# A change to a kernel

A Trainium2 kernel in Tile for eight cores. Each change is traced through the code before it is run; then its result is given, and at the end why.

## The inputs

From the reference program:

~~~python
D_MODEL = 2048
BATCH = 1
SEQ = 512
DEPTH = 1
P_DIM = 256
CHUNK = 64
MIX_WIDTH = D_MODEL
MLSTM_WIDTH = MIX_WIDTH // 2
MLSTM_HEADS = 8
MLSTM_HEAD_DIM = MLSTM_WIDTH // MLSTM_HEADS
QK_CONV = 4
POOL_WIDTH = MIX_WIDTH - MLSTM_WIDTH
POOL_WINDOWS = (2, 4, 8, 16)
POOL_GROUPS = len(POOL_WINDOWS)
POOL_GROUP_WIDTH = POOL_WIDTH // POOL_GROUPS
D_FF = 4 * D_MODEL
IN_COLS = 4 * MLSTM_WIDTH + 2 * MLSTM_HEADS + POOL_WIDTH
SPLITS = [MLSTM_WIDTH, 2 * MLSTM_WIDTH, 3 * MLSTM_WIDTH, 4 * MLSTM_WIDTH,
          4 * MLSTM_WIDTH + MLSTM_HEADS, 4 * MLSTM_WIDTH + 2 * MLSTM_HEADS]
EPS = 1e-6
kernel_name = "hybrid_mlstm_pool_stream_block"
_drawn_inputs = setup_float32
def setup_float32(seed: int = 0) -> dict:
    key = jax.random.key(0)
    ks = jax.random.split(key, 24)
    H = MLSTM_HEADS
    nrm = lambda k, shape, s: jax.random.normal(k, shape, jnp.float32) * s
    gain = lambda k, shape: 1.0 + 0.05 * jax.random.normal(k, shape, jnp.float32)
    f_bias = jnp.linspace(3.0, 6.0, H, dtype=jnp.float32)
    b_gates = jnp.concatenate([
        nrm(ks[3], (DEPTH, H), 0.1),
        f_bias[None, :] + nrm(ks[4], (DEPTH, H), 0.1)], axis=-1)
    return {
        "x": nrm(ks[0], (BATCH, SEQ, D_MODEL), 1.0),
        "p": nrm(ks[1], (DEPTH, BATCH, SEQ, P_DIM), 1.0),
        "w_in": nrm(ks[2], (DEPTH, D_MODEL, IN_COLS), D_MODEL ** -0.5),
        "b_gates": b_gates,
        "w_qk_conv": nrm(ks[5], (DEPTH, QK_CONV, 2 * MLSTM_WIDTH), QK_CONV ** -0.5),
        "g_mlstm": gain(ks[6], (DEPTH, MLSTM_WIDTH)),
        "w_pool": nrm(ks[7], (DEPTH, POOL_GROUPS, POOL_GROUP_WIDTH, POOL_GROUP_WIDTH), POOL_GROUP_WIDTH ** -0.5),
        "pool_scale": gain(ks[8], (DEPTH, POOL_WIDTH)),
        "w_out": nrm(ks[9], (DEPTH, MIX_WIDTH, D_MODEL), MIX_WIDTH ** -0.5),
        "g_mix_pre": gain(ks[10], (DEPTH, D_MODEL)),
        "g_mix_post": gain(ks[11], (DEPTH, D_MODEL)),
        "w_ff1": nrm(ks[12], (DEPTH, D_MODEL, D_FF), D_MODEL ** -0.5),
        "w_ff2": nrm(ks[13], (DEPTH, D_FF, D_MODEL), D_FF ** -0.5),
        "g_ff_pre": gain(ks[14], (DEPTH, D_MODEL)),
        "g_ff_post": gain(ks[15], (DEPTH, D_MODEL)),
        "w_ple_proj": nrm(ks[16], (DEPTH, P_DIM, D_MODEL), P_DIM ** -0.5),
        "w_ple_gate": nrm(ks[17], (DEPTH, D_MODEL, D_MODEL), D_MODEL ** -0.5),
        "g_ple_gate": gain(ks[18], (DEPTH, D_MODEL)),
        "g_ple_post": gain(ks[19], (DEPTH, D_MODEL)),
    }
def setup_float32(seed=0):
    import zlib
    import numpy as np
    out = dict(_drawn_inputs(seed))
    spreads = {}
    factors = {'g_mlstm': 3.085, 'g_ple_gate': 5.804}
    for name, (base, spread) in spreads.items():
        noise = np.random.default_rng([zlib.crc32(name.encode()), seed]).standard_normal(out[name].shape)
        drawn = base * np.exp(spread * noise) if base else spread * noise
        out[name] = __import__('jax').numpy.asarray(drawn.astype(out[name].dtype))
    for name, factor in factors.items():
        out[name] = (out[name] * factor).astype(out[name].dtype)
    return out
def setup_inputs():
    return {k: jnp.asarray(v).astype(jnp.bfloat16) for k, v in setup_float32(0).items()}
~~~

## The kernel

This version passes the check below.

~~~python
import numpy as np
import ml_dtypes
import concourse.bass as bass
import concourse.tile as tile
from concourse import mybir
BF = mybir.dt.bfloat16
F32 = mybir.dt.float32
ACT = mybir.ActivationFunctionType
ALU = mybir.AluOpType
ALL8 = ("core_a", "core_b", "hbm")
EPS = 1e-6
D = 2048
GRP = [list(range(8))]
KORD = [kt for f in range(2) for kt in range(16) if (kt % 4) // 2 == f]
WINDOWS = (2, 4, 8, 16)
def input_shard_spec():
    return {
        "w_ff1": (None, None, ALL8),
        "w_ff2": (None, ALL8, None),
    }
def const_f32():
    i = np.arange(128)
    ident = np.eye(128, dtype=np.float32)
    tri = np.concatenate([(i[:, None] <= i[None, :]).astype(np.float32), np.ones((128, 128), np.float32)], 1)
    grp = ((i[:, None] % 32) == (i[None, :] % 32)).astype(np.float32) / D
    return np.concatenate([ident, tri, grp], 1)
def const_bf():
    i = np.arange(128)
    ident = np.eye(128, dtype=np.float32)
    mask = np.where(i[:, None] <= i[None, :], 0.0, -1e30).astype(np.float32)
    j = np.arange(32)
    sel = [((j[None, :] // 16 == t) & (j[None, :] % 16 == i[:, None] % 16)).astype(np.float32) for t in range(2)]
    return np.concatenate([ident, mask] + sel, 1).astype(ml_dtypes.bfloat16)
def pool_table():
    i = np.arange(128)
    tabs = []
    for c in range(8):
        w = WINDOWS[c // 2]
        d = i[None, :] - i[:, None]
        band = ((d >= 0) & (d < w)).astype(np.float64)
        eye = np.eye(128)
        first = band / np.minimum(i + 1, w)[None, :] - eye
        diag = band / w - eye
        off = ((d + 128 >= 0) & (d + 128 < w)).astype(np.float64) / w
        tabs.append(np.concatenate([first, diag, off], 1))
    return np.concatenate(tabs, 0).astype(ml_dtypes.bfloat16)
def kernel(tc, ins, outs):
    nc = tc.nc
    out = outs[0]
    pid = nc.partition_id()
    PE, V, S, G, SP = nc.tensor, nc.vector, nc.scalar, nc.gpsimd, nc.sync
    cf_d = nc.inline_tensor(const_f32(), name="cf_tab")
    cb_d = nc.inline_tensor(const_bf(), name="cb_tab")
    pt_d = nc.inline_tensor(pool_table(), name="pool_tab")
    x2 = ins["x"][0]
    p2 = ins["p"][0, 0]
    w_in = ins["w_in"][0].rearrange("(kt p) c -> p kt c", p=128)
    w_out = ins["w_out"][0]
    w_ff1 = ins["w_ff1"][0].rearrange("(kt p) c -> p kt c", p=128)
    w_ff2 = ins["w_ff2"][0].rearrange("(kt p) c -> p kt c", p=128)
    w_gate = ins["w_ple_gate"][0].rearrange("(kt p) c -> p kt c", p=128)
    w_pp = ins["w_ple_proj"][0].rearrange("(kt p) c -> p kt c", p=128)
    S.preload_act_table_set("natural_log_exp_and_others")
    with (
        tc.sbuf_pool(name="fix", bufs=1) as fix,
        tc.sbuf_pool(name="reg", bufs=1) as reg,
        tc.sbuf_pool(name="wrk", bufs=2) as wrk,
        tc.sbuf_pool(name="snd", bufs=3) as sndp,
        tc.psum_pool(name="mm", bufs=4) as mmp,
        tc.psum_pool(name="tp", bufs=2) as tpp,
        tc.psum_pool(name="sm", bufs=2) as smp,
    ):
        def mm(name):
            return mmp.tile([128, 512], F32, name=name, tag="mm")
        def sm(shape, name):
            return smp.tile(shape, F32, name=name, tag="sm")
        KB = 1024
        xt = [reg.tile([128, D], BF, name=f"x{i}", offset=4 * KB * i) for i in range(4)]
        xnT = [reg.tile([128, 16, 256], BF, name=f"xnT{h}", offset=16 * KB + 8 * KB * h) for h in range(2)]
        wqk = reg.tile([128, 16, 256], BF, name="wqk", offset=32 * KB)
        wnat = reg.tile([128, 16, 400], BF, name="wnat", offset=40 * KB)
        junk = reg.tile([128, D], BF, name="junk", offset=40 * KB + 12800)
        FT0 = 40 * KB + 12800 + 4096
        wpp = reg.tile([128, 2, D], BF, name="wpp", offset=FT0)
        WO0 = FT0 + 8 * KB
        wop = reg.tile([128, 2, D], BF, name="wop", offset=WO0)
        F10 = WO0 + 8 * KB
        wf1 = reg.tile([128, 16, 1024], BF, name="wf1", offset=F10)
        cf = fix.tile([128, 512], F32, name="cf")
        cb = fix.tile([128, 320], BF, name="cb")
        rows = fix.tile([48, 128], BF, name="rows")
        rows2 = fix.tile([16, 128], BF, name="rows2")
        bg = fix.tile([128, 16], BF, name="bg")
        gml = fix.tile([128, 128], BF, name="gml")
        ptab = fix.tile([128, 3, 128], BF, name="ptab")
        wpl = fix.tile([128, 256], BF, name="wpl")
        woh = fix.tile([128, D], BF, name="woh")
        xo = [fix.tile([128, 512], BF, name=f"xo{h}") for h in range(2)]
        po = [fix.tile([32, 256], BF, name=f"po{h}") for h in range(2)]
        gbc = {g: fix.tile([128, 512], BF, name="bc_" + g) for g in ("g_mix_post", "g_ff_post", "g_ple_post")}
        V.memset(rows2[:], 0.0)
        for lt in range(4):
            SP.dma_start(out=xt[lt][:], in_=x2[128 * lt:128 * lt + 128, :])
        S.dma_start(out=cb[:], in_=cb_d[:, :])
        S.dma_start(out=rows[0:16, :], in_=ins["g_mix_pre"][0].rearrange("(r c) -> r c", c=128))
        S.dma_start(out=rows[16:32, :], in_=ins["g_ff_pre"][0].rearrange("(r c) -> r c", c=128))
        S.dma_start(out=rows[32:48, :], in_=ins["g_ple_gate"][0].rearrange("(r c) -> r c", c=128))
        G.dma_start(out=cf[:], in_=cf_d[:, :])
        for j in range(2):
            SP.dma_start(out=wqk[:, :, 128 * j:128 * j + 128], in_=w_in[:, :, bass.ds(pid * 128 + 1024 * j, 128)])
        G.dma_start(out=rows2[0:4, :], in_=ins["w_qk_conv"][0][:, bass.ds(pid * 128, 128)])
        G.dma_start(out=rows2[4:8, :], in_=ins["w_qk_conv"][0][:, bass.ds(pid * 128 + 1024, 128)])
        G.dma_start(
            out=rows2[8:10, :],
            in_=ins["pool_scale"][0].rearrange("(r c) -> r c", c=128)[bass.ds((pid // 2) * 2, 2), :],
        )
        G.dma_start(out=bg[:], in_=ins["b_gates"][0:1, :].to_broadcast([128, 16]))
        G.dma_start(out=gml[:], in_=ins["g_mlstm"][0:1, bass.ds(pid * 128, 128)].to_broadcast([128, 128]))
        G.dma_start(out=ptab[:], in_=pt_d[bass.ds(pid * 128, 128), :].rearrange("p (a b) -> p a b", a=3))
        G.dma_start(out=wpl[:], in_=ins["w_pool"][0].rearrange("g c d -> (g c) d")[bass.ds(pid * 128, 128), :])
        for h in range(2):
            for n in range(4):
                G.dma_start(out=xo[h][32 * n:32 * n + 32, :], in_=x2[bass.ds(pid * 32 + 256 * h, 32), 512 * n:512 * n + 512])
            G.dma_start(out=po[h][:], in_=p2[bass.ds(pid * 32 + 256 * h, 32), :])
        for gname in gbc:
            for n in range(4):
                G.dma_start(out=gbc[gname][32 * n:32 * n + 32, :], in_=ins[gname][0:1, 512 * n:512 * n + 512].to_broadcast([32, 512]))
        SP.dma_start(out=wnat[:, :, 0:128], in_=w_in[:, :, bass.ds(pid * 128 + 2048, 128)])
        SP.dma_start(out=wnat[:, :, 128:144], in_=w_in[:, :, 4096:4112])
        SP.dma_start(out=wnat[:, :, 144:272], in_=w_in[:, :, bass.ds(pid * 128 + 4112, 128)])
        SP.dma_start(out=wnat[:, :, 272:400], in_=w_in[:, :, bass.ds(pid * 128 + 3072, 128)])
        SP.dma_start(out=wop[:], in_=w_out[bass.ds((pid // 2) * 256 + 1024, 256), :].rearrange("(k p) c -> p k c", p=128))
        SP.dma_start(out=woh[:], in_=w_out[bass.ds(pid * 128, 128), :])
        SP.dma_start(out=wpp[:], in_=w_pp)
        for q in range(4):
            SP.dma_start(out=wf1[:, 4 * q:4 * q + 4, :], in_=w_ff1[:, 4 * q:4 * q + 4, :])
        identb, maskb = cb[:, 0:128], cb[:, 128:256]
        sel = [cb[:, 256:288], cb[:, 288:320]]
        identf, trif, grpf = cf[:, 0:128], cf[:, 128:384], cf[:, 384:512]
        onesq = fix.tile([128, 128], F32, name="onesq")
        V.memset(onesq[:], 1.0)
        epst = fix.tile([128, 1], F32, name="epst")
        V.memset(epst[:], EPS)
        gT = fix.tile([128, 48], F32, name="gT")
        gT2 = fix.tile([128, 16], F32, name="gT2")
        def cols1():
            gps = tpp.tile([128, 48], BF, name="gps", tag="tp")
            PE.transpose(gps[:], rows[:], cb[0:48, 0:48])
            V.tensor_copy(gT[:], gps[:])
        def cols2():
            gps = tpp.tile([128, 16], BF, name="gps2", tag="tp")
            PE.transpose(gps[:], rows2[:], cb[0:16, 0:16])
            V.tensor_copy(gT2[:], gps[:])
        def rsqrt_col(dst, src, scale):
            S.activation(dst, src, ACT.Ln, bias=epst[:], scale=scale)
            S.activation(dst, dst, ACT.Exp, scale=-0.5)
        xss = fix.tile([128, 4], F32, name="xss")
        xrs = fix.tile([128, 4], F32, name="xrs")
        xng = fix.tile([128, 4], F32, name="xng")
        RB = [wrk.tile([128, 256], F32, name=f"RB{h}", tag="rl") for h in range(2)]
        def x_tr(lt, b, eng):
            h, l2 = lt // 2, lt % 2
            tp = tpp.tile([128, 8, 128], BF, name="xtp", tag="tp")
            for k in range(8):
                PE.transpose(tp[:, k, :], xt[lt][:, (8 * b + k) * 128:(8 * b + k) * 128 + 128], identb)
            dst = xnT[h][:, 8 * b:8 * b + 8, l2 * 128:l2 * 128 + 128]
            if eng is V:
                V.tensor_tensor(dst, tp[:], gT[:, 8 * b:8 * b + 8].unsqueeze(2).to_broadcast([128, 8, 128]), ALU.mult)
            else:
                for k in range(8):
                    S.activation(dst[:, k, :], tp[:, k, :], ACT.Copy, scale=gT[:, 8 * b + k:8 * b + k + 1])
        def x_sq(lt):
            S.activation(junk[:], xt[lt][:], ACT.Square, accum_out=xss[:, lt:lt + 1])
        def x_rstd(h):
            c = slice(2 * h, 2 * h + 2)
            rsqrt_col(xrs[:, c], xss[:, c], 1.0 / D)
            G.tensor_scalar(xng[:, c], xrs[:, c], -1.0, None, ALU.mult)
        def x_diag(h):
            dg = wrk.tile([128, 2, 128], F32, name="dg", bufs=1)
            for l2 in range(2):
                V.tensor_scalar(dg[:, l2, :], identf, xrs[:, 2 * h + l2:2 * h + l2 + 1], None, ALU.mult)
            return dg
        def x_bcast(h, dg):
            ps = sm([128, 256], "rbp")
            PE.matmul(ps[:], lhsT=onesq[:], rhs=dg[:].rearrange("p a b -> p (a b)"), start=True, stop=True)
            S.activation(RB[h][:], ps[:], ACT.Copy)
        qkr = fix.tile([128, 2, 3 + 512], F32, name="qkr")
        V.memset(qkr[:, :, 0:3], 0.0)
        qkT = fix.tile([128, 2, 512], BF, name="qkT")
        v1 = fix.tile([128, 4, 129], BF, name="v1")
        V.memset(v1[:, :, 128:129], 1.0)
        un = fix.tile([128, 4, 128], BF, name="un")
        acol = fix.tile([128, 4], F32, name="acol")
        carry = fix.tile([1, 2], F32, name="carry")
        Wp = fix.tile([128, D], BF, name="Wp")
        r1 = [fix.tile([128, 4, 2, 512], BF, name=f"rcv{h}") for h in range(2)]
        hna = [fix.tile([128, 8, 512], BF, name=f"hna{h}") for h in range(2)]
        go = [wrk.tile([128, 2, 128], F32, name=f"go{h}", bufs=1) for h in range(2)]
        gcol = [wrk.tile([128, 2, 2], F32, name=f"gcol{h}", bufs=1) for h in range(2)]
        def qk_mm(h, j):
            qk = mm("qk")
            for kt in range(16):
                PE.matmul(qk[:, 0:256], lhsT=wqk[:, kt, 128 * j:128 * j + 128], rhs=xnT[h][:, kt, :],
                          start=(kt == 0), stop=(kt == 15))
            return qk
        def conv_a(h, j, qk):
            c0 = 256 * h
            V.tensor_tensor(qkr[:, j, 3 + c0:3 + c0 + 256], qk[:, 0:256], RB[h][:], ALU.mult)
            zs = wrk.tile([128, 2, 256], F32, name="zs", tag="zs")
            z, sg = zs[:, 0, :], zs[:, 1, :]
            w0 = 4 * j
            V.tensor_scalar(z, qkr[:, j, c0 + 3:c0 + 259], gT2[:, w0 + 3:w0 + 4], None, ALU.mult)
            for k in range(3):
                V.scalar_tensor_tensor(z, qkr[:, j, c0 + k:c0 + k + 256], gT2[:, w0 + k:w0 + k + 1], z, ALU.mult, ALU.add)
            S.activation(sg, z, ACT.Exp, scale=-1.0)
            G.tensor_scalar(sg, sg, 1e18, 1.0, ALU.min, ALU.add)
            return h, j, z, sg
        def conv_b(h, j, z, sg):
            S.activation(sg, sg, ACT.Ln)
            S.activation(sg, sg, ACT.Exp, scale=-1.0)
            G.tensor_tensor(qkT[:, j, 256 * h:256 * h + 256], z, sg, ALU.mult)
        def vg_mm(lt):
            h, l2 = lt // 2, lt % 2
            pn = mm("pn")
            for kt in range(16):
                PE.matmul(pn[:, 0:144], lhsT=xnT[h][:, kt, 128 * l2:128 * l2 + 128], rhs=wnat[:, kt, 0:144],
                          start=(kt == 0), stop=(kt == 15))
            return pn
        def gates(h, pns):
            gt = wrk.tile([128, 2, 16], F32, name="gt")
            for l2 in range(2):
                V.scalar_tensor_tensor(gt[:, l2, :], pns[l2][:, 128:144], xrs[:, 2 * h + l2:2 * h + l2 + 1], bg[:], ALU.mult, ALU.add)
            V.tensor_copy(gcol[h][:, :, 1:2], gt[:, :, bass.ds(pid + 8, 1)])
            V.tensor_copy(gcol[h][:, :, 0:1], gt[:, :, bass.ds(pid, 1)])
            ax = wrk.tile([128, 2], F32, name="ax")
            lf = wrk.tile([128, 2], F32, name="lf")
            S.activation(ax[:], gcol[h][:, :, 1], ACT.Abs)
            S.activation(ax[:], ax[:], ACT.Exp, scale=-1.0)
            S.activation(ax[:], ax[:], ACT.Ln, bias=1.0)
            for l2 in range(2):
                lt = 2 * h + l2
                S.activation(v1[:, lt, 0:128], pns[l2][:, 0:128], ACT.Copy, scale=xrs[:, lt:lt + 1])
            V.scalar_tensor_tensor(lf[:], gcol[h][:, :, 1], 0.0, ax[:], ALU.min, ALU.subtract)
            return lf
        def uo_mm(lt):
            h, l2 = lt // 2, lt % 2
            pn = mm("pn")
            for kt in range(16):
                PE.matmul(pn[:, 0:256], lhsT=xnT[h][:, kt, 128 * l2:128 * l2 + 128], rhs=wnat[:, kt, 144:400],
                          start=(kt == 0), stop=(kt == 15))
            return pn
        def uo_post(lt, pn):
            h, l2 = lt // 2, lt % 2
            V.tensor_scalar(un[:, lt, :], pn[:, 0:128], xrs[:, lt:lt + 1], None, ALU.mult)
            g = go[h][:, l2, :]
            S.activation(g, pn[:, 128:256], ACT.Exp, scale=xng[:, lt:lt + 1])
            G.tensor_scalar(g, g, 1e18, 1.0, ALU.min, ALU.add)
            S.activation(g, g, ACT.Ln)
            S.activation(g, g, ACT.Exp, scale=-1.0)
            G.tensor_tensor(g, g, gml[:], ALU.mult)
        hT = [fix.tile([128, 2, 8, 16], BF, name=f"hT{h}") for h in range(2)]
        pT = [fix.tile([128, 2, 8, 16], BF, name=f"pT{h}") for h in range(2)]
        def perm_dst(t, l2):
            return t[:, :, 4 * l2:4 * l2 + 4, :].rearrange("p t s i -> p s t i")
        Mbs, Pts, nms, expms, hhs = [None] * 2, [None] * 2, [None] * 4, [None] * 2, [None] * 4
        def gate_rows(h, lf):
            rp = sm([1, 512], "rp")
            PE.matmul(rp[:, 0:256], lhsT=lf[:, 0:1], rhs=trif[:, 0:256], start=True, stop=False)
            PE.matmul(rp[:, 128:256], lhsT=lf[:, 1:2], rhs=trif[:, 0:128], start=False, stop=True)
            for l2 in range(2):
                PE.matmul(rp[:, 256 + 128 * l2:384 + 128 * l2], lhsT=gcol[h][:, l2, 0:1], rhs=identf, start=True, stop=True)
            brow = wrk.tile([1, 256], F32, name="brow", bufs=1)
            Mrow = wrk.tile([1, 256], F32, name="Mrow", bufs=1)
            V.tensor_scalar(brow[:], rp[:, 0:256], 0.0 if h == 0 else carry[:, 0:1], None, ALU.add)
            ar = wrk.tile([1, 256], F32, name="ar", bufs=1)
            V.tensor_tensor(ar[:], rp[:, 256:512], brow[:], ALU.subtract)
            V.tensor_tensor_scan(Mrow[:], ar[:], ar[:], 0.0 if h == 0 else carry[:, 1:2], ALU.max, ALU.max)
            nM = wrk.tile([1, 256], F32, name="nM", bufs=1)
            V.tensor_scalar(nM[:], Mrow[:], -1.0, None, ALU.mult)
            bm = wrk.tile([1, 256], F32, name="bm", bufs=1)
            V.tensor_tensor(bm[:], brow[:], Mrow[:], ALU.add)
            if h == 0:
                V.tensor_copy(carry[:, 0:1], brow[:, 255:256])
                V.tensor_copy(carry[:, 1:2], Mrow[:, 255:256])
            return ar, nM, bm
        def gate_cols(h, ar, nM, bm):
            cp = sm([128, 4], "cp")
            for l2 in range(2):
                PE.matmul(cp[:, l2:l2 + 1], lhsT=ar[:, 128 * l2:128 * l2 + 128], rhs=onesq[0:1, 0:1], start=True, stop=True)
                PE.matmul(cp[:, 2 + l2:3 + l2], lhsT=bm[:, 128 * l2:128 * l2 + 128], rhs=onesq[0:1, 0:1], start=True, stop=True)
            V.tensor_copy(acol[:, 2 * h:2 * h + 2], cp[:, 0:2])
            expms[h] = wrk.tile([128, 2], F32, name="expm")
            S.activation(expms[h][:], cp[:, 2:4], ACT.Exp, scale=-1.0)
            Mb = mm("Mb")
            PE.matmul(Mb[:, 0:256], lhsT=onesq[0:1, :], rhs=nM[:], start=True, stop=True)
            PE.matmul(Mb[:, 256:512], lhsT=onesq[0:1, :], rhs=nM[:], start=True, stop=False)
            PE.matmul(Mb[:, 256:512].rearrange("p (a b) -> p a b", a=2), lhsT=identb,
                      rhs=maskb.unsqueeze(1).to_broadcast([128, 2, 128]), start=False, stop=True)
            Mbs[h] = Mb
        def scores(h):
            c0, Mb = 256 * h, Mbs[h]
            Pts[h] = []
            for jt in range(2 * h + 2):
                W = wrk.tile([128, 256], F32, name="W")
                sp = mm("sp")
                P = wrk.tile([128, 256], BF, name=f"P{jt}", bufs=1)
                lo = 0
                if jt < 2 * h:
                    S.activation(W[:], Mb[:, 0:256], ACT.Exp, bias=acol[:, jt:jt + 1])
                elif jt == 2 * h:
                    S.activation(W[:, 0:128], Mb[:, 256:384], ACT.Exp, bias=acol[:, jt:jt + 1])
                    S.activation(W[:, 128:256], Mb[:, 128:256], ACT.Exp, bias=acol[:, jt:jt + 1])
                else:
                    lo = 128
                    S.activation(W[:, 128:256], Mb[:, 384:512], ACT.Exp, bias=acol[:, jt:jt + 1])
                PE.matmul(sp[:, lo:256], lhsT=qkT[:, 1, 128 * jt:128 * jt + 128], rhs=qkT[:, 0, c0 + lo:c0 + 256], start=True, stop=True)
                V.scalar_tensor_tensor(P[:, lo:256], sp[:, lo:256], 128.0 ** -0.5, W[:, lo:256], ALU.mult, ALU.mult)
                Pts[h].append(P)
        def numer(lt):
            h, l2 = lt // 2, lt % 2
            nm = mm("nm")
            for jt in range(lt + 1):
                PE.matmul(nm[:, 0:129], lhsT=Pts[h][jt][:, 128 * l2:128 * l2 + 128], rhs=v1[:, jt, :], start=(jt == 0), stop=(jt == lt))
            dn = wrk.tile([128, 1], F32, name="dn")
            V.scalar_tensor_tensor(dn[:], nm[:, 128:129], -1.0, expms[h][:, l2:l2 + 1], ALU.mult, ALU.max)
            V.tensor_tensor(dn[:], nm[:, 128:129], dn[:], ALU.max)
            V.reciprocal(dn[:], dn[:])
            nms[lt] = nm, dn
        def numer_b(lt):
            h, l2 = lt // 2, lt % 2
            nm, dn = nms[lt]
            ss = wrk.tile([128, 1], F32, name="hss")
            jk = wrk.tile([128, 128], BF, name="jk")
            S.activation(jk[:], nm[:, 0:128], ACT.Square, scale=dn[:], accum_out=ss[:])
            rsqrt_col(ss[:], ss[:], 1.0 / 128)
            V.tensor_tensor(ss[:], ss[:], dn[:], ALU.mult)
            hh = wrk.tile([128, 128], BF, name="hh")
            V.scalar_tensor_tensor(hh[:], nm[:, 0:128], ss[:], go[h][:, l2, :], ALU.mult, ALU.mult)
            hhs[lt] = hh
        def h_tr(lt):
            h, l2 = lt // 2, lt % 2
            tp = tpp.tile([128, 128], BF, name="htp", tag="tp")
            PE.transpose(tp[:], hhs[lt][:], identb)
            V.tensor_copy(perm_dst(hT[h], l2), tp[:].rearrange("p (s t i) -> p s t i", s=4, t=2))
        def pooling(lt):
            h, l2 = lt // 2, lt % 2
            pp = mm("pp")
            PE.matmul(pp[:, 0:128], lhsT=un[:, lt, :], rhs=ptab[:, 0 if lt == 0 else 1, :], start=True, stop=(lt == 0))
            if lt > 0:
                PE.matmul(pp[:, 0:128], lhsT=un[:, lt - 1, :], rhs=ptab[:, 2, :], start=False, stop=True)
            S.activation(perm_dst(pT[h], l2), pp[:, 0:128].rearrange("p (s t i) -> p s t i", s=4, t=2), ACT.Copy)
        def make_wt():
            tp = tpp.tile([128, 2, 128], BF, name="wtp", tag="tp")
            wT = wrk.tile([128, 2, 128], BF, name="wT")
            for k in range(2):
                PE.transpose(tp[:, k, :], wpl[:, 128 * k:128 * k + 128], identb)
                S.activation(wT[:, k, :], tp[:, k, :], ACT.Copy, scale=gT2[:, 8 + k:9 + k])
            return wT
        def make_wp(wT, n):
            ps = mm("wps")
            for k in range(2):
                PE.matmul(ps[:], lhsT=wT[:, k, :], rhs=wop[:, k, 512 * n:512 * n + 512], start=(k == 0), stop=(k == 1))
            S.activation(Wp[:, 512 * n:512 * n + 512], ps[:], ACT.Copy)
        def exchange(h, produce, stream, between=None):
            between = between or {}
            with tc.collective(replica_groups=GRP, shared_outs=[r1[h][:]], sems=1, stream=stream) as cc:
                (sem,) = cc.sems
                total = 0
                for n in range(4):
                    snd = sndp.tile([128, 2, 512], BF, name="snd")
                    for t in range(2):
                        ps = mm("ps")
                        produce(n, t, ps)
                        if n == 3:
                            S.activation(snd[:, t, 0:256], ps[:, 0:256], ACT.Copy)
                            V.tensor_copy(snd[:, t, 256:512], ps[:, 256:512])
                            total += cc.remote_dma_broadcast_einops(
                                r1[h][:, n, t, :], snd[:, t, :], remote_sem=sem,
                                rearrange="R (S i) f -> S (R i) f", sizes={"i": 16})
                        elif t == 0:
                            S.activation(snd[:, t, :], ps[:], ACT.Copy)
                        else:
                            V.tensor_copy(snd[:, t, :], ps[:])
                            total += cc.remote_dma_broadcast_einops(
                                r1[h][:, n, :, :], snd[:], remote_sem=sem,
                                rearrange="R (S i) t f -> S (R i) t f", sizes={"i": 16})
                        if 2 * n + t in between:
                            between[2 * n + t]()
                cc.wait_inc(sem, total, acquire=[r1[h][:]])
        def gather(h, mine, stream):
            with tc.collective(replica_groups=GRP, shared_outs=[hna[h][:]], sems=2, stream=stream) as cc:
                incs = [cc.remote_dma_broadcast_einops(hna[h][:, :, 256 * c:256 * c + 256], mine[:, 256 * c:256 * c + 256],
                                                       remote_sem=cc.sems[c], repeat="R p f -> S p R f") for c in range(2)]
                for c in range(2):
                    cc.wait_inc(cc.sems[c], incs[c], acquire=[hna[h][:, :, 256 * c:256 * c + 256]])
        def row_ms(src):
            jk = wrk.tile([128, 512], BF, name="rj", bufs=1)
            ss = wrk.tile([128, 1], F32, name="rss")
            S.activation(jk[:], src, ACT.Square, accum_out=ss[:])
            ps = sm([128, 1], "rps")
            PE.matmul(ps[:], lhsT=grpf, rhs=ss[:], start=True, stop=True)
            return ps
        hres = [fix.tile([128, 512], BF, name=f"hres{h}") for h in range(2)]
        hbf = [fix.tile([128, 512], BF, name=f"hbf{h}") for h in range(2)]
        st = [fix.tile([128, 8], F32, name=f"st{h}") for h in range(2)]
        def post_sum(h, gpost, mid=None):
            ps = mm("sum")
            for t in range(2):
                for n in range(4):
                    PE.matmul(ps[32 * n:32 * n + 32, :], lhsT=sel[t], rhs=r1[h][:, n, t, :], start=(t == 0), stop=(t == 1),
                              tile_position=(0, 32 * n))
            if mid:
                mid()
            ms = row_ms(ps[:])
            tmp = wrk.tile([128, 512], F32, name="tmp", tag="z", bufs=1)
            V.tensor_tensor(tmp[:], ps[:], gpost[:], ALU.mult)
            return tmp, ms
        def post_res(h, tmp, ms, resid, deferred):
            c = st[h]
            if deferred:
                S.activation(c[:, 3:4], ms[:], ACT.Ln, bias=epst[:], scale=c[:, 1:2])
                S.activation(c[:, 4:5], c[:, 3:4], ACT.Exp, scale=-0.5, bias=c[:, 2:3])
            else:
                rsqrt_col(c[:, 4:5], ms[:], 1.0)
            for f in range(2):
                w = slice(256 * f, 256 * f + 256)
                V.scalar_tensor_tensor(hbf[h][:, w], tmp[:, w], c[:, 4:5], resid[:, w], ALU.mult, ALU.add)
        def post_h(h, tmp, resid):
            V.scalar_tensor_tensor(hres[h][:], tmp[:], st[h][:, 4:5], resid, ALU.mult, ALU.add)
        def ff_stat(h):
            c, ms = st[h], row_ms(hres[h][:])
            S.activation(c[:, 0:1], ms[:], ACT.Ln, bias=epst[:], scale=1.0)
            S.activation(c[:, 1:2], c[:, 0:1], ACT.Exp, scale=-2.0)
            V.tensor_scalar(c[:, 2:3], c[:, 0:1], -1.0, None, ALU.mult)
        def gate_stat(h):
            c, ms = st[h], row_ms(hres[h][:])
            rsqrt_col(c[:, 5:6], ms[:], 1.0)
            V.tensor_scalar(c[:, 6:7], c[:, 5:6], -1.0, None, ALU.mult)
        def pre_tr(h, gcol0):
            tp = tpp.tile([128, 4, 4, 32], BF, name="hntp", tag="tp")
            hn = wrk.tile([128, 4, 4, 32], BF, name="hn")
            for f in range(2):
                for kk in (2 * f, 2 * f + 1):
                    PE.transpose(tp[:, kk, :, :].rearrange("p n t -> p (n t)"), hbf[h][:, 128 * kk:128 * kk + 128], identb)
                V.tensor_tensor(hn[:, 2 * f:2 * f + 2], tp[:, 2 * f:2 * f + 2],
                                gT[:, gcol0:gcol0 + 16].rearrange("p (n k) -> p k n", n=4)[:, 2 * f:2 * f + 2, :].unsqueeze(3).to_broadcast([128, 2, 4, 32]), ALU.mult)
            return hn
        es = [fix.tile([128, 512], F32, name=f"es{h}") for h in range(2)]
        def make_e(h):
            tp = tpp.tile([128, 2, 32], BF, name="ptp", tag="tp")
            for k in range(2):
                PE.transpose(tp[:, k, :], po[h][:, 128 * k:128 * k + 128], cb[0:32, 0:32])
            pTt = wrk.tile([128, 2, 32], BF, name="pTt")
            V.tensor_copy(pTt[:], tp[:])
            ps = mm("eps")
            for k in range(2):
                for n in range(4):
                    PE.matmul(ps[32 * n:32 * n + 32, :], lhsT=pTt[:, k, :], rhs=wpp[:, k, 512 * n:512 * n + 512],
                              start=(k == 0), stop=(k == 1), tile_position=(0, 32 * n))
            V.tensor_copy(es[h][:], ps[:])
        def out_proj(h, between=None):
            def produce(n, t, ps):
                PE.matmul(ps[:], lhsT=hT[h][:, t, :, :].rearrange("p s i -> p (s i)"), rhs=woh[:, 512 * n:512 * n + 512], start=True, stop=False)
                PE.matmul(ps[:], lhsT=pT[h][:, t, :, :].rearrange("p s i -> p (s i)"), rhs=Wp[:, 512 * n:512 * n + 512], start=False, stop=True)
            exchange(h, produce, f"s{h}", between)
        ffT = [reg.tile([128, 8, 2, 8, 16], BF, name=f"ffT{h}", offset=FT0 + 4 * KB * h) for h in range(2)]
        wf2 = [reg.tile([128, D], BF, name=f"wf2_{k}", offset=4 * KB * k) for k in range(8)]
        wg = []
        for kt in range(16):
            off = 32 * KB + 4 * KB * kt if kt < 6 else WO0 + 4 * KB * (kt - 6) if kt < 8 else F10 + 4 * KB * (kt - 8)
            wg.append(reg.tile([128, D], BF, name=f"wg{kt}", offset=off))
        loads = [(wf2[k], w_ff2[:, k, :]) for k in range(8)] + [(wg[k], w_gate[:, k, :]) for k in range(16)]
        def load_next():
            dst, src = loads.pop(0)
            S.dma_start(out=dst[:], in_=src)
        def ff1(h, ht):
            hv = hna[h][:].rearrange("p R (k n t) -> p R k n t", k=4, n=4)
            ps = mm("f1")
            for kt in KORD:
                PE.matmul(ps[:, 0:256].rearrange("p (R t) -> p R t", R=8), lhsT=wf1[:, kt, 128 * ht:128 * ht + 128],
                          rhs=hv[:, :, kt % 4, kt // 4, :], start=(kt == KORD[0]), stop=(kt == KORD[-1]))
            rl = wrk.tile([128, 256], F32, name="rl")
            S.activation(rl[:], ps[:, 0:256], ACT.Relu)
            load_next()
            rv = rl[:].rearrange("p (s t i) -> p s t i", s=8, t=2)
            V.tensor_tensor(ffT[h][:, ht, :, :, :].rearrange("p t s i -> p s t i"), rv, rv, ALU.mult)
        def ff2(h, between=None):
            def produce(n, t, ps):
                for ht in range(8):
                    PE.matmul(ps[:], lhsT=ffT[h][:, ht, t, :, :].rearrange("p s i -> p (s i)"), rhs=wf2[ht][:, 512 * n:512 * n + 512],
                              start=(ht == 0), stop=(ht == 7))
            exchange(h, produce, f"s{h}", between)
        def gate_mm(hn, ps, lo, hi):
            for kt in KORD[lo:hi]:
                for n in range(4):
                    PE.matmul(ps[32 * n:32 * n + 32, :], lhsT=hn[:, kt % 4, kt // 4, :], rhs=wg[kt][:, 512 * n:512 * n + 512],
                              start=(kt == KORD[0]), stop=(kt == KORD[-1]), tile_position=(0, 32 * n))
        def finish(h, ps):
            sg = wrk.tile([128, 512], F32, name="gsg", tag="zs")
            ws = [slice(256 * f, 256 * f + 256) for f in range(2)]
            ss = wrk.tile([128, 2], F32, name="fss")
            jk = wrk.tile([128, 512], BF, name="rj", bufs=1)
            for w in ws:
                S.activation(sg[:, w], ps[:, w], ACT.Exp, scale=st[h][:, 6:7])
                V.tensor_scalar(sg[:, w], sg[:, w], 1e18, 1.0, ALU.min, ALU.add)
            for w in ws:
                S.activation(sg[:, w], sg[:, w], ACT.Ln)
            for w in ws:
                S.activation(sg[:, w], sg[:, w], ACT.Exp, scale=-1.0)
                V.tensor_tensor(sg[:, w], sg[:, w], es[h][:, w], ALU.mult)
            for f, w in enumerate(ws):
                S.activation(jk[:, w], sg[:, w], ACT.Square, accum_out=ss[:, f:f + 1])
                V.tensor_tensor(sg[:, w], sg[:, w], gbc["g_ple_post"][:, w], ALU.mult)
            ms = sm([128, 1], "rps")
            for f in range(2):
                PE.matmul(ms[:], lhsT=grpf, rhs=ss[:, f:f + 1], start=(f == 0), stop=(f == 1))
            c = st[h][:, 7:8]
            rsqrt_col(c, ms[:], 1.0)
            for w in ws:
                V.scalar_tensor_tensor(hbf[h][:, w], sg[:, w], c, hres[h][:, w], ALU.mult, ALU.add)
            gather(h, hbf[h][:], f"s{h}")
            for f in range(2):
                for n in range(4):
                    eng = SP if n % 2 == 0 else S
                    eng.dma_start(
                        out=out[0, 256 * h:256 * h + 256, 512 * n + 256 * f:512 * n + 256 * f + 256].rearrange("(R t) f -> t R f", R=8),
                        in_=hna[h][32 * n:32 * n + 32, :, 256 * f:256 * f + 256])
        ET = mybir.EngineType
        sched = tc.manual_schedule(engines={ET.PE, ET.Activation, ET.DVE})
        sched.__enter__()
        x_sq(0)
        x_sq(1)
        cols1()
        x_tr(0, 0, V)
        x_tr(0, 1, V)
        x_rstd(0)
        x_sq(2)
        x_tr(1, 0, V)
        x_tr(1, 1, V)
        x_sq(3)
        x_rstd(1)
        dg = x_diag(0)
        x_bcast(0, dg)
        x_tr(2, 0, V)
        x_tr(2, 1, S)
        qk00 = qk_mm(0, 0)
        x_tr(3, 0, V)
        x_tr(3, 1, S)
        cols2()
        dg = x_diag(1)
        c00 = conv_a(0, 0, qk00)
        x_bcast(1, dg)
        qk01 = qk_mm(0, 1)
        conv_b(*c00)
        c01 = conv_a(0, 1, qk01)
        vA = [vg_mm(0), vg_mm(1)]
        lfA = gates(0, vA)
        conv_b(*c01)
        qk10 = qk_mm(1, 0)
        rowsA = gate_rows(0, lfA)
        qk11 = qk_mm(1, 1)
        gate_cols(0, *rowsA)
        pn = uo_mm(0)
        scores(0)
        c10 = conv_a(1, 0, qk10)
        uo_post(0, pn)
        pn = uo_mm(1)
        uo_post(1, pn)
        numer(0)
        numer(1)
        numer_b(0)
        numer_b(1)
        wT = make_wt()
        conv_b(*c10)
        c11 = conv_a(1, 1, qk11)
        vB = [vg_mm(2), vg_mm(3)]
        pooling(0)
        pooling(1)
        for n in range(4):
            make_wp(wT, n)
        h_tr(0)
        h_tr(1)
        lfB = gates(1, vB)
        conv_b(*c11)
        out_proj(0)
        rowsB = gate_rows(1, lfB)
        pn = uo_mm(2)
        uo_post(2, pn)
        gate_cols(1, *rowsB)
        pn = uo_mm(3)
        scores(1)
        uo_post(3, pn)
        A = post_sum(0, gbc["g_mix_post"])
        post_res(0, *A, xo[0][:], False)
        hn = pre_tr(0, 16)
        gather(0, hn[:].rearrange("p k n t -> p (k n t)"), "s0")
        post_h(0, A[0], xo[0][:])
        numer(2)
        numer(3)
        numer_b(2)
        numer_b(3)
        pooling(2)
        pooling(3)
        h_tr(2)
        h_tr(3)
        out_proj(1)
        make_e(0)
        make_e(1)
        ff_stat(0)
        for ht in range(8):
            ff1(0, ht)
            if ht == 1:
                A = post_sum(1, gbc["g_mix_post"])
                post_res(1, *A, xo[1][:], False)
            if ht == 2:
                hn = pre_tr(1, 16)
                gather(1, hn[:].rearrange("p k n t -> p (k n t)"), "s1")
                post_h(1, A[0], xo[1][:])
            if ht == 4:
                ff_stat(1)
        for ht in range(8):
            ff1(1, ht)
        ff2(0, {k: load_next for k in range(8)})
        keep = {}
        def b0():
            keep["A"] = post_sum(0, gbc["g_ff_post"])
            post_res(0, *keep["A"], hres[0][:], True)
        def b1():
            keep["hn"] = pre_tr(0, 32)
            post_h(0, keep["A"][0], hres[0][:])
        def b2():
            gate_stat(0)
        ff2(1, {2: b0, 3: b1, 5: b2})
        gA, gB = mm("gate"), mm("gate")
        gate_mm(keep["hn"], gA, 0, 8)
        A = post_sum(1, gbc["g_ff_post"], lambda: gate_mm(keep["hn"], gA, 8, 11))
        gate_mm(keep["hn"], gA, 11, 16)
        post_res(1, *A, hres[1][:], True)
        hn = pre_tr(1, 32)
        post_h(1, A[0], hres[1][:])
        gate_mm(hn, gB, 0, 4)
        gate_stat(1)
        gate_mm(hn, gB, 4, 16)
        finish(0, gA)
        finish(1, gB)
        sched.__exit__(None, None, None)
~~~

## The check

Each version is built for the chip and then run in the instruction-level simulator with its race detector on. The run must end, and the outputs must be finite and agree with the reference within bounds. A version can fail by a data race, a semaphore race, a deadlock, NaN or inf, wrong values, a read of memory that it has not written, or a refusal by the build. The simulator fills memory that was never written with NaN and refuses most reads of bytes that still belong to an earlier tile. Tile gives a tile its slot at its first write; tiles of one tag take their slots in the order in which the code first writes them, while other ready work may be reordered; a deadlock over slots is found when the kernel is built.

## Change 1, to the kernel above

~~~diff
--- before.py
+++ after.py
@@ -30,7 +30,8 @@
     mask = np.where(i[:, None] <= i[None, :], 0.0, -1e30).astype(np.float32)
     j = np.arange(32)
     sel = [((j[None, :] // 16 == t) & (j[None, :] % 16 == i[:, None] % 16)).astype(np.float32) for t in range(2)]
-    return np.concatenate([ident, mask] + sel, 1).astype(ml_dtypes.bfloat16)
+    exp4 = (i[:, None] == i[None, :] // 32).astype(np.float32)
+    return np.concatenate([ident, mask] + sel + [exp4], 1).astype(ml_dtypes.bfloat16)
 def pool_table():
     i = np.arange(128)
     tabs = []
@@ -79,15 +80,18 @@
         xnT = [reg.tile([128, 16, 256], BF, name=f"xnT{h}", offset=16 * KB + 8 * KB * h) for h in range(2)]
         wqk = reg.tile([128, 16, 256], BF, name="wqk", offset=32 * KB)
         wnat = reg.tile([128, 16, 400], BF, name="wnat", offset=40 * KB)
-        junk = reg.tile([128, D], BF, name="junk", offset=40 * KB + 12800)
         FT0 = 40 * KB + 12800 + 4096
         wpp = reg.tile([128, 2, D], BF, name="wpp", offset=FT0)
         WO0 = FT0 + 8 * KB
         wop = reg.tile([128, 2, D], BF, name="wop", offset=WO0)
         F10 = WO0 + 8 * KB
         wf1 = reg.tile([128, 16, 1024], BF, name="wf1", offset=F10)
+        r1 = [fix.tile([128, 4, 2, 512], BF, name=f"rcv{h}") for h in range(2)]
+        hna = [fix.tile([128, 8, 512], BF, name=f"hna{h}") for h in range(2)]
+        junk = hna[1][:, 0:4, :].rearrange("p a b -> p (a b)")
         cf = fix.tile([128, 512], F32, name="cf")
-        cb = fix.tile([128, 320], BF, name="cb")
+        cb = fix.tile([128, 448], BF, name="cb")
+        grow = reg.tile([4, 3, 512], BF, name="grow", offset=40 * KB + 12800)
         rows = fix.tile([48, 128], BF, name="rows")
         rows2 = fix.tile([16, 128], BF, name="rows2")
         bg = fix.tile([128, 16], BF, name="bg")
@@ -118,22 +122,23 @@
         G.dma_start(out=gml[:], in_=ins["g_mlstm"][0:1, bass.ds(pid * 128, 128)].to_broadcast([128, 128]))
         G.dma_start(out=ptab[:], in_=pt_d[bass.ds(pid * 128, 128), :].rearrange("p (a b) -> p a b", a=3))
         G.dma_start(out=wpl[:], in_=ins["w_pool"][0].rearrange("g c d -> (g c) d")[bass.ds(pid * 128, 128), :])
-        for h in range(2):
-            for n in range(4):
-                G.dma_start(out=xo[h][32 * n:32 * n + 32, :], in_=x2[bass.ds(pid * 32 + 256 * h, 32), 512 * n:512 * n + 512])
-            G.dma_start(out=po[h][:], in_=p2[bass.ds(pid * 32 + 256 * h, 32), :])
-        for gname in gbc:
-            for n in range(4):
-                G.dma_start(out=gbc[gname][32 * n:32 * n + 32, :], in_=ins[gname][0:1, 512 * n:512 * n + 512].to_broadcast([32, 512]))
         SP.dma_start(out=wnat[:, :, 0:128], in_=w_in[:, :, bass.ds(pid * 128 + 2048, 128)])
         SP.dma_start(out=wnat[:, :, 128:144], in_=w_in[:, :, 4096:4112])
         SP.dma_start(out=wnat[:, :, 144:272], in_=w_in[:, :, bass.ds(pid * 128 + 4112, 128)])
         SP.dma_start(out=wnat[:, :, 272:400], in_=w_in[:, :, bass.ds(pid * 128 + 3072, 128)])
-        SP.dma_start(out=wop[:], in_=w_out[bass.ds((pid // 2) * 256 + 1024, 256), :].rearrange("(k p) c -> p k c", p=128))
-        SP.dma_start(out=woh[:], in_=w_out[bass.ds(pid * 128, 128), :])
-        SP.dma_start(out=wpp[:], in_=w_pp)
-        for q in range(4):
-            SP.dma_start(out=wf1[:, 4 * q:4 * q + 4, :], in_=w_ff1[:, 4 * q:4 * q + 4, :])
+        small = [(grow[:, i, :], ins[g].rearrange("o (n f) -> (o n) f", n=4)) for i, g in enumerate(gbc)]
+        for h in range(2):
+            small += [(xo[h][32 * n:32 * n + 32, :], x2[bass.ds(pid * 32 + 256 * h, 32), 512 * n:512 * n + 512]) for n in range(4)]
+        small += [(po[h][:], p2[bass.ds(pid * 32 + 256 * h, 32), :]) for h in range(2)]
+        big = [(wop[:], w_out[bass.ds((pid // 2) * 256 + 1024, 256), :].rearrange("(k p) c -> p k c", p=128)),
+               (woh[:], w_out[bass.ds(pid * 128, 128), :]), (wpp[:], w_pp)]
+        big += [(wf1[:, 4 * q:4 * q + 4, :], w_ff1[:, 4 * q:4 * q + 4, :]) for q in range(4)]
+        for dst, src in big:
+            SP.dma_start(out=dst, in_=src)
+            for _ in range(3):
+                if small:
+                    dst, src = small.pop(0)
+                    SP.dma_start(out=dst, in_=src)
         identb, maskb = cb[:, 0:128], cb[:, 128:256]
         sel = [cb[:, 256:288], cb[:, 288:320]]
         identf, trif, grpf = cf[:, 0:128], cf[:, 128:384], cf[:, 384:512]
@@ -170,7 +175,7 @@
                 for k in range(8):
                     S.activation(dst[:, k, :], tp[:, k, :], ACT.Copy, scale=gT[:, 8 * b + k:8 * b + k + 1])
         def x_sq(lt):
-            S.activation(junk[:], xt[lt][:], ACT.Square, accum_out=xss[:, lt:lt + 1])
+            S.activation(junk, xt[lt][:], ACT.Square, accum_out=xss[:, lt:lt + 1])
         def x_rstd(h):
             c = slice(2 * h, 2 * h + 2)
             rsqrt_col(xrs[:, c], xss[:, c], 1.0 / D)
@@ -193,8 +198,6 @@
         acol = fix.tile([128, 4], F32, name="acol")
         carry = fix.tile([1, 2], F32, name="carry")
         Wp = fix.tile([128, D], BF, name="Wp")
-        r1 = [fix.tile([128, 4, 2, 512], BF, name=f"rcv{h}") for h in range(2)]
-        hna = [fix.tile([128, 8, 512], BF, name=f"hna{h}") for h in range(2)]
         go = [wrk.tile([128, 2, 128], F32, name=f"go{h}", bufs=1) for h in range(2)]
         gcol = [wrk.tile([128, 2, 2], F32, name=f"gcol{h}", bufs=1) for h in range(2)]
         def qk_mm(h, j):
@@ -213,9 +216,9 @@
             for k in range(3):
                 V.scalar_tensor_tensor(z, qkr[:, j, c0 + k:c0 + k + 256], gT2[:, w0 + k:w0 + k + 1], z, ALU.mult, ALU.add)
             S.activation(sg, z, ACT.Exp, scale=-1.0)
-            G.tensor_scalar(sg, sg, 1e18, 1.0, ALU.min, ALU.add)
             return h, j, z, sg
         def conv_b(h, j, z, sg):
+            V.tensor_scalar(sg, sg, 1e18, 1.0, ALU.min, ALU.add)
             S.activation(sg, sg, ACT.Ln)
             S.activation(sg, sg, ACT.Exp, scale=-1.0)
             G.tensor_tensor(qkT[:, j, 256 * h:256 * h + 256], z, sg, ALU.mult)
@@ -254,7 +257,9 @@
             V.tensor_scalar(un[:, lt, :], pn[:, 0:128], xrs[:, lt:lt + 1], None, ALU.mult)
             g = go[h][:, l2, :]
             S.activation(g, pn[:, 128:256], ACT.Exp, scale=xng[:, lt:lt + 1])
-            G.tensor_scalar(g, g, 1e18, 1.0, ALU.min, ALU.add)
+        def uo_b(lt):
+            g = go[lt // 2][:, lt % 2, :]
+            V.tensor_scalar(g, g, 1e18, 1.0, ALU.min, ALU.add)
             S.activation(g, g, ACT.Ln)
             S.activation(g, g, ACT.Exp, scale=-1.0)
             G.tensor_tensor(g, g, gml[:], ALU.mult)
@@ -333,6 +338,10 @@
             jk = wrk.tile([128, 128], BF, name="jk")
             S.activation(jk[:], nm[:, 0:128], ACT.Square, scale=dn[:], accum_out=ss[:])
             rsqrt_col(ss[:], ss[:], 1.0 / 128)
+            nms[lt] = nm, dn, ss
+        def numer_c(lt):
+            h, l2 = lt // 2, lt % 2
+            nm, dn, ss = nms[lt]
             V.tensor_tensor(ss[:], ss[:], dn[:], ALU.mult)
             hh = wrk.tile([128, 128], BF, name="hh")
             V.scalar_tensor_tensor(hh[:], nm[:, 0:128], ss[:], go[h][:, l2, :], ALU.mult, ALU.mult)
@@ -349,6 +358,10 @@
             if lt > 0:
                 PE.matmul(pp[:, 0:128], lhsT=un[:, lt - 1, :], rhs=ptab[:, 2, :], start=False, stop=True)
             S.activation(perm_dst(pT[h], l2), pp[:, 0:128].rearrange("p (s t i) -> p s t i", s=4, t=2), ACT.Copy)
+        def make_gain(i, gname):
+            ps = mm("gps3")
+            PE.matmul(ps[:], lhsT=cb[0:4, 320:448], rhs=grow[:, i, :], start=True, stop=True)
+            S.activation(gbc[gname][:], ps[:], ACT.Copy)
         def make_wt():
             tp = tpp.tile([128, 2, 128], BF, name="wtp", tag="tp")
             wT = wrk.tile([128, 2, 128], BF, name="wT")
@@ -560,36 +573,46 @@
         rowsA = gate_rows(0, lfA)
         qk11 = qk_mm(1, 1)
         gate_cols(0, *rowsA)
+        wT = make_wt()
         pn = uo_mm(0)
         scores(0)
-        c10 = conv_a(1, 0, qk10)
         uo_post(0, pn)
         pn = uo_mm(1)
+        c10 = conv_a(1, 0, qk10)
+        uo_b(0)
         uo_post(1, pn)
         numer(0)
         numer(1)
         numer_b(0)
-        numer_b(1)
-        wT = make_wt()
+        uo_b(1)
         conv_b(*c10)
         c11 = conv_a(1, 1, qk11)
-        vB = [vg_mm(2), vg_mm(3)]
+        numer_c(0)
+        numer_b(1)
+        make_wp(wT, 0)
+        make_wp(wT, 1)
         pooling(0)
         pooling(1)
-        for n in range(4):
-            make_wp(wT, n)
+        numer_c(1)
+        vB = [vg_mm(2)]
         h_tr(0)
         h_tr(1)
+        make_wp(wT, 2)
+        make_wp(wT, 3)
+        conv_b(*c11)
+        vB.append(vg_mm(3))
         lfB = gates(1, vB)
-        conv_b(*c11)
         out_proj(0)
         rowsB = gate_rows(1, lfB)
         pn = uo_mm(2)
         uo_post(2, pn)
         gate_cols(1, *rowsB)
         pn = uo_mm(3)
+        make_gain(0, "g_mix_post")
+        uo_b(2)
         scores(1)
         uo_post(3, pn)
+        uo_b(3)
         A = post_sum(0, gbc["g_mix_post"])
         post_res(0, *A, xo[0][:], False)
         hn = pre_tr(0, 16)
@@ -599,11 +622,15 @@
         numer(3)
         numer_b(2)
         numer_b(3)
+        numer_c(2)
+        numer_c(3)
         pooling(2)
         pooling(3)
         h_tr(2)
         h_tr(3)
         out_proj(1)
+        make_gain(1, "g_ff_post")
+        make_gain(2, "g_ple_post")
         make_e(0)
         make_e(1)
         ff_stat(0)
~~~

### Trace

1. Hunks, in order.
 - `const_bf` gains `exp4`, so the table is 128+128+64+128 = 448 columns; `cb` follows.
 - The `junk` tile (4096 B at 53760) is removed. `junk` becomes a view of `hna[1][:, 0:4, :]`; `r1` and `hna` are created earlier.
 - `grow` [4,3,512] BF is placed at the old `junk` offset.
 - Loads of `xo` and `po` go from the G queue to SP, interleaved with the big weights. The `gbc` broadcast DMAs vanish.
 - `x_sq` writes the view.
 - The clamp in `conv_a` moves to `conv_b` on V; the tail of `uo_post` becomes `uo_b`, its clamp on V.
 - `numer_b` splits into `numer_b` and `numer_c`; `nms` carries a triple.
 - `make_gain` is new (tag "mm").
 - The main sequence is reordered around both halves.

2. The gain expansion. `exp4[r, m]` is 1 where r == m // 32, so rows 0..3 cover columns 0..127. `lhsT=cb[0:4, 320:448]` is [4,128] and `rhs=grow[:, i, :]` is [4,512], both bf16 in SBUF from partition 0. The output [128,512] fp32 fills exactly one PSUM bank. Row m of the result is `grow[m//32, i, :]`. The source view `"o (n f) -> (o n) f", n=4` turns [1,2048] into [4,512], so partition 32n+t holds gain elements 512n..512n+511. The removed DMA put the same there. One product by 1.0 plus zeros is exact, and the bf16 copy returns the original value. Index i follows the `gbc` dictionary order: mix, ff, ple; the three calls use 0, 1, 2 with those names. `start=True` opens the group, so old bits in the bank do not matter. Closed.

3. Are all moved loads issued? `small` has 3 + 4 + 4 + 2 = 13 entries and `big` has 3 + 4 = 7. The inner loop pops up to 3 after each big one: 3, 3, 3, 3, 1, 0, 0. All 13 go out. Rebinding `dst, src` inside the inner loop does no harm, since the big DMA has already been issued and the outer iterator rebinds. No entry casts, so HWDGE is allowed; the Trainium skill ties only cast and accumulate to SWDGE among these features. `po[h]`, `xo[h]` and `grow` all have their writes before the main sequence. `gbc` is first written by `make_gain`: index 0 precedes `post_sum(0, gbc["g_mix_post"])`; index 1 precedes `b0`; index 2 precedes `finish`. Closed.

4. Placement of `grow`. It occupies 53760..56832. `wnat` is 40960 + 12800 = 53760 at its end, and `wpp` starts at 57856, so neither overlaps. `wg[5]` is at 32 KB + 20 KB = 53248..57344 and does overlap. It is load number 13 counted from 0 and is popped at the 14th `ff1`, `ff1(1, 5)`. The last read of `grow`, `make_gain(2, ...)`, stands before `make_e(0)` and thus before every `ff1`. Tile's release of `grow` gates that DMA, with no cycle since the read is earlier in code.

5. Space, since the sum is large. `reg` ends at 74240 + 32768 = 107008. `fix`: constants, rows, gains, weights and `xo`/`po`/`gbc` come to 15264; `onesq` through `xng` bring 16084; `qkr` 4120, `qkT` 2048, `v1` 1032, `un` 1024, `acol` and `carry` 24, `Wp` 4096 bring 28428; `r1` and `hna` 32768 bring 61196; `hT`, `pT`, `hres`, `hbf`, `st`, `es` bring 71500. `wrk`: 26232. `snd`: 3 × 2048 = 6144. The total is 210884. Rounding each small tile to 32 B adds about 540, giving 211424. The Trainium skill's SBUF page gives about 208 KiB usable, 212992. The growth is only 256 B in `cb`. It fits by about 1.5 KiB under this sum. PSUM stays 4+2+2 = 8 banks.

6. Can `junk` in `hna[1]` collide with a peer's remote write? The writes are the four ACT Squares in `x_sq(0..3)`, all early on one engine. The first remote write into `hna[1]` is a peer's `gather(1, ...)`. That collective names `shared_outs=[hna[h][:]]`, so Tile has this tile's earlier accesses to order its readiness behind. There is also a chain through data: the peer's `gather(1)` uses `post_sum(1)`, which needs `r1[1]` from this core. This core's sends to `r1[1]` depend on `xrs[:, 2:4]`, computed from `xss` by ACT after every `x_sq`. The peer therefore cannot arrive before those Squares finish. The view holds 4 × 512 = 2048 contiguous bf16, the shape of `xt[lt]`. Nobody reads junk values: `ff1(1)` reads `hna[1]` after the gather has replaced all [128, 8, 512]. Closed.

7. Data order of the split functions. `conv_a` leaves `sg` as exp(-z); `conv_b` clamps it on V, then ACT takes Ln and Exp, then G multiplies. All four `conv_b` calls stay ahead of their `scores`: c00 and c01 before `scores(0)`, c10 and c11 before `scores(1)`. `uo_b(0)` and `uo_b(1)` precede `numer_c(0)` and `numer_c(1)`, which read `go[0]`; `uo_b(2)` and `uo_b(3)` precede `numer_c(2)` and `numer_c(3)`. Each `uo_b` follows its `uo_post`. The triple in `nms` is set by `numer_b(lt)` before `numer_c(lt)` unpacks it. `h_tr(0)` and `h_tr(1)` follow both `numer_c` calls. `pooling(1)` needs `un` 0 and 1, both written. `vB` holds tiles 2 and 3 before `gates(1, vB)`. `make_wt` moved up needs `wpl` and `gT2`; `cols2` is earlier. Closed.

8. Slots of tag "mm" (4) under the manual order. After `gate_cols(0)` live are qk10, qk11 and Mb; `uo_mm(0)` makes four. Does the first `sp` in `scores(0)` wait forever? Its slot can come from Mb, whose readers are the three ACT Exps of jt 0 and jt 1. These need two W tiles (bufs 2) and `acol`, not `sp`; ACT runs ahead, Mb is released, `sp` 0 takes the slot, P0 frees it, and `sp` 1 follows. The only new ACT work ahead is the two `make_wt` copies, fed by earlier PE transposes. Then `uo_mm(1)` finds a slot after P1 or `uo_post(0)`. `conv_a(1, 0, qk10)` and `uo_post(1)` precede `numer(0)`, so live become qk11, nm0, nm1. qk11 goes in `conv_a(1, 1, qk11)`, nm0 in `numer_c(0)`. Two `wps` and two `pp` tiles pass beside nm1 and are read by ACT at once. nm1 goes before `vg_mm(2)`. `make_wp(wT, 2)` and `make_wp(wT, 3)` run beside one `pn`, then `vg_mm(3)`. In the second half Mb, `uo_mm(3)` and `gps3` make three, with `gps3` freed by ACT before `scores(1)`; `sp` tiles cycle. No cycle is found.

9. Other tags. `zs` (2): c10 is written after c00 and c01 finish, c11 after `conv_b(*c10)`. `dn`, `hss`, `jk`, `hh` (2 each): two tiles per half, and the first half's are done before `numer(2)`. `tp` (2): `wtp` is drained by the two copies before `htp`. `P0`, `P1` (1 each): read by `numer(0)` and `numer(1)` before `scores(1)` rewrites them. The new V clamps are single-input SBUF fp32 operations from partition 0, and `min` with 1e18 still bounds an overflowed exp before Ln.

10. Weighing. No step reached a fault. The riskiest new access is the `junk` Square into `hna[1]`, closed by `shared_outs=[hna[h][:]]` and by the data chain through `exchange(1)`. Next are the SBUF total, with a growth of 256 B, and the tight `scores(0)` slots, released by ACT's reads of Mb. The forecast is that the version passes.

Verdict before the run: it passes the check (chance of passing: 88 in 100).

### Result

The version passed the check.

## Why change 1 passed

A near version deadlocked:

~~~text
concourse.bass_interp.DeadlockException: Deadlock detected!
Tile junk_131 (needed by I-263, InstActivation from kernel.py::176) is waiting for a slot of tag 'offset=53760 bytes=4096 bufs=1 align_bytes=32' of pool 'reg' (bufs=1); live tiles on the bytes of that tag's free slots: grow_137.
If tiles on the same bytes must be live at the same time, give one of them other bytes, for example with offset= or a larger ring window.
Core 0, ins I-264, InstActivation from kernel.py::176 deadlocked waiting for instruction I-263, InstActivation from kernel.py::176 to complete in instruction I-264
[cut]
~~~

From that version to this one:

~~~diff
--- before.py
+++ after.py
@@ -81,5 +81,4 @@
         wqk = reg.tile([128, 16, 256], BF, name="wqk", offset=32 * KB)
         wnat = reg.tile([128, 16, 400], BF, name="wnat", offset=40 * KB)
-        junk = reg.tile([128, D], BF, name="junk", offset=40 * KB + 12800)
         FT0 = 40 * KB + 12800 + 4096
         wpp = reg.tile([128, 2, D], BF, name="wpp", offset=FT0)
@@ -88,4 +87,7 @@
         F10 = WO0 + 8 * KB
         wf1 = reg.tile([128, 16, 1024], BF, name="wf1", offset=F10)
+        r1 = [fix.tile([128, 4, 2, 512], BF, name=f"rcv{h}") for h in range(2)]
+        hna = [fix.tile([128, 8, 512], BF, name=f"hna{h}") for h in range(2)]
+        junk = hna[1][:, 0:4, :].rearrange("p a b -> p (a b)")
         cf = fix.tile([128, 512], F32, name="cf")
         cb = fix.tile([128, 448], BF, name="cb")
@@ -174,5 +176,5 @@
                     S.activation(dst[:, k, :], tp[:, k, :], ACT.Copy, scale=gT[:, 8 * b + k:8 * b + k + 1])
         def x_sq(lt):
-            S.activation(junk[:], xt[lt][:], ACT.Square, accum_out=xss[:, lt:lt + 1])
+            S.activation(junk, xt[lt][:], ACT.Square, accum_out=xss[:, lt:lt + 1])
         def x_rstd(h):
             c = slice(2 * h, 2 * h + 2)
@@ -197,6 +199,4 @@
         carry = fix.tile([1, 2], F32, name="carry")
         Wp = fix.tile([128, D], BF, name="Wp")
-        r1 = [fix.tile([128, 4, 2, 512], BF, name=f"rcv{h}") for h in range(2)]
-        hna = [fix.tile([128, 8, 512], BF, name=f"hna{h}") for h in range(2)]
         go = [wrk.tile([128, 2, 128], F32, name=f"go{h}", bufs=1) for h in range(2)]
         gcol = [wrk.tile([128, 2, 2], F32, name=f"gcol{h}", bufs=1) for h in range(2)]
~~~

The easiest place to break is the scratch output of `x_sq`. The change puts `grow` at `offset=40 * KB + 12800`, which is 53760, the old home of `junk`. SP DMAs write `grow` while loading, before the code reaches `x_sq(0)`, and its last reader is `make_gain(2, "g_ple_post")`, after `out_proj(1)`.

The near version kept `junk` on those bytes. Its message says `junk_131`, needed by I-263, waits for the slot at 53760 while `grow_137` is live; I-264, from the same line 176 (the Square in `x_sq`), waits for I-263. Releasing `grow` needs the `make_gain` matmuls. Under `tc.manual_schedule` these stay far behind the first Squares, whose sums lead to the normalised data. That closes the cycle. The rule, from the message, is that a tile cannot take bytes on which another tile is live. The first write sets the order here, not the earlier `tile()` call.

`junk = hna[1][:, 0:4, :].rearrange("p a b -> p (a b)")` prevents it: the Squares write part of a tile with its own bytes, so no Square waits for `grow`; only the later load of `wg[5]` does, and it comes after the last read of `grow`. The view holds 4 × 512 = 2048 values, as `xt[lt]` does, and nobody reads them. The next writer is `gather(1, ...)`. It names the buffer in `shared_outs=[hna[h][:]]`, and its peers need this core's later `exchange(1)` data first. In the original kernel `junk` was safe at 53760 because `grow` did not exist.

On a chip. No chip run of this version is shown, and a pass in the simulator leaves that open.

The trace in hindsight. The forecast was right. Steps 4 and 6 decided it together: no earlier tile holds the bytes of `grow` and `wg[5]` takes them only after its release, and the Squares' scratch in `hna[1]` is finished before any peer can write there. The recount agrees: 13 small and 7 big loads, `wg[5]` as the 14th load, 210884 B plus about 540 B of rounding, and 2048 values in the view. The trace did not say that `junk` left on its old bytes would deadlock; the near run shows that. The pass settles the "mm" slot order of step 8 and the space of step 5, where the sum alone left about 1.5 KiB.

To carry over. When a new tile is placed on another tile's fixed bytes, compare first writes and last reads in the manual order: a tile loaded early and read late blocks any tile that must first write those bytes in between.
